# A change to a kernel

A Trainium2 kernel in raw Bass. Each change is traced through the code before it is run; then its result is given, and at the end why.

## The inputs

From the reference program:

~~~python
D_MODEL = 1024
BATCH = 1
SEQ = 256
DEPTH = 2
DEC_BATCH = 8
DEC_SEQ = 8
PAST_LEN = 2048
PAGE_SIZE = 128
N_MEM = 256
D_A = 512
K_A = 31
D_B = 1024
K_B = 4
H_B = 8
BW_B = D_B // H_B
LRU_C = 8.0
D_C = 512
H_C = 4
DH_C = D_C // H_C
N_BRANCH = 3
D_IN = 2 * D_A + 2 * D_B + D_C + N_BRANCH * D_MODEL
SPLITS = (2 * D_A, 2 * D_A + D_B, 2 * D_A + 2 * D_B, 2 * D_A + 2 * D_B + D_C)
D_FF = 2816
N_EXPERTS = 8
TOP_K = 2
D_FF_E = 2816
N_DENSE = (DEPTH + 1) // 2
N_MOE = DEPTH // 2
ALPHA = (2.0 * DEPTH) ** 0.25
BETA = (8.0 * DEPTH) ** -0.25
LN_EPS = 1e-5
kernel_name = 'hybrid_conv_rglru_memxattn_decoder_step'
~~~

The reference program's inputs, by name, type and shape:

~~~text
x_prompt: float32 [1, 256, 1024]
x_sample: float32 [8, 8, 1024]
state_conv_a: float32 [2, 8, 30, 512]
state_conv_b: float32 [2, 8, 3, 1024]
state_rglru: float32 [2, 8, 1024]
cache_mem_k: float32 [2, 8, 256, 4, 128]
cache_mem_v: float32 [2, 8, 256, 4, 128]
mem_prompt: float32 [1, 256, 1024]
w_in: float32 [2, 1024, 6656]
b_in: float32 [2, 6656]
w_conv_a: float32 [2, 31, 512]
b_conv_a: float32 [2, 512]
ln_a_g: float32 [2, 512]
ln_a_b: float32 [2, 512]
w_a_out: float32 [2, 512, 1024]
w_conv_b: float32 [2, 4, 1024]
b_conv_b: float32 [2, 1024]
w_rg_a: float32 [2, 8, 128, 128]
b_rg_a: float32 [2, 1024]
w_rg_x: float32 [2, 8, 128, 128]
b_rg_x: float32 [2, 1024]
lru_lambda: float32 [2, 1024]
w_b_out: float32 [2, 1024, 1024]
w_mem_kv: float32 [2, 1024, 1024]
w_c_out: float32 [2, 512, 1024]
w_mix_out: float32 [2, 1024, 1024]
ln1_g: float32 [2, 1024]
ln1_b: float32 [2, 1024]
w_ff_gate: float32 [1, 1024, 2816]
w_ff_up: float32 [1, 1024, 2816]
w_ff_down: float32 [1, 2816, 1024]
w_router: float32 [1, 1024, 8]
b_router: float32 [1, 8]
w_e_gate: float32 [1, 8, 1024, 2816]
w_e_up: float32 [1, 8, 1024, 2816]
w_e_down: float32 [1, 8, 2816, 1024]
ln2_g: float32 [2, 1024]
ln2_b: float32 [2, 1024]
~~~

## The kernel

This version passes the check below. Parts that the changes do not touch are left out, as marked.

~~~python
from contextlib import ExitStack
import concourse.bass as bass
from concourse import mybir
F32 = mybir.dt.float32
F32R = mybir.dt.float32r
I32 = mybir.dt.int32
U32 = mybir.dt.uint32
ALU = mybir.AluOpType
ACT = mybir.ActivationFunctionType
AX = mybir.AxisListType
P = 128
DEPTH = 2
D = 1024
KT = D // P
SEQ, DEC, DSEQ = 256, 8, 8
NSAMP = DEC * DSEQ
T = SEQ + NSAMP
TOK = [0, 128, T - 128]
DUP = 64
N_MEM = 256
D_A, K_A = 512, 31
D_B, K_B = 1024, 4
D_C, H_C = 512, 4
JA, JB, JC = D_A // P, D_B // P, D_C // P
D_IN = 2 * D_A + 2 * D_B + D_C + 3 * D
D_FF = 2816
FT = D_FF // P
NE = 8
CAP = T // 2
CAP_B = CAP - P
NO_ROW = 4096
ALPHA = (2.0 * DEPTH) ** 0.25
EPS = 1e-5
QSCALE = float(P) ** -0.5
LN_STEPS = len(TOK)
HIST = 1 + JB + 2 + JA
SLOTS = 6
E_SLOTS = 11
SPLITS = 3
AHEAD = 2
UNIT = 1024
SBUF_FIRST, SBUF_END = 16512, 229344
BANKS = 8
TURN = (2, 0, 1)
MEAN_AFTER = 2
TAIL, HEAD = T, T + NSAMP
LAST = 3
SCORES = [0, 1, 2, 3, 8, 4, 5, 6, 7, 9]
BRANCHES = [(2, "yc"), (0, "ya"), (1, "yb")]
SEG_A = K_A - 1 + DSEQ
SEG_B = K_B - 1 + DSEQ
LEN_A = K_A - 1 + SEQ + DEC * SEG_A
LEN_B = K_B - 1 + SEQ + DEC * SEG_B
_c = 0
COL = {}
# ... lines 56 to 60 left out
NCOL = _c
PAIR = 2 * UNIT
CHUNKS = [[2 * j, 2 * j + 1] for j in range(5)] + [[FT // 2 - 1]]
NJ = len(CHUNKS)
POSITIONS = []
# ... lines 66 to 69 left out
NPOS = len(POSITIONS)
HI_A, HI_B, LO_B, LO_A = slice(0, P), slice(P, CAP), slice(CAP, CAP + CAP_B), slice(CAP + CAP_B, 2 * CAP)
BOTH_B, HI = slice(P, CAP + CAP_B), slice(0, CAP)
AT = {_key: _n for _n, _key in enumerate(POSITIONS)}
MID = 3 * len(CHUNKS[0])
SLOT_OF = [1, 2, 3, 4] + (NJ - 2) * [0, 1, 2, 3, 4, 5] + [1, 2, 3, 0, 5]
RING_ROW = {_s: _n for _n, _s in enumerate(dict.fromkeys(SLOT_OF))}
E_RING = 6
SPLIT_AHEAD, LOAD_AHEAD = 5, 10
BANK_G, BANK_U, BANK_T, BANK_X, BANK_D, BANK_DB = 0, 1, 2, 3, 4, 6
XT_TILES = [(BANK_G, 0, 3), (BANK_X, 3, 3), (BANK_U, 6, 2)]
def unit_at(n):
    kind, f = POSITIONS[n]
    return {"gate": 4 * f, "up": 4 * f + 2, "down": 2 * FT + 2 * f}[kind]
def before_in_slot(m):
    q = m - 1
    while SLOT_OF[q % NPOS] != SLOT_OF[m % NPOS]:
        q -= 1
    return q
def fills_of(slot, n=NPOS):
    return sum(s == slot for s in SLOT_OF[:n])
assert len(SLOT_OF) == NPOS
assert all(m - before_in_slot(m) >= SPLIT_AHEAD for m in range(NPOS))
ZA_U, ZA_G, ZB, ZG, ZQ, ZM = 0, JA, 2 * JA, 2 * JA + JB, 2 * JA + 2 * JB, 2 * JA + 2 * JB + JC
class Tile:
    def __init__(self, bank, use):
        self.bank, self.use, self.done = bank, use, None
class Plan:
    def __init__(self):
        self.steps = 0
        self.tiles = {}
        self.next_bank = 0
        self.uses = [0] * BANKS
        self.unit_done = []
        self.unit_of = {}
        self.split = {}
    def tile(self, *key, bank=None):
        if bank is None:
            bank = self.next_bank
            self.next_bank = (bank + 1) % BANKS
        self.tiles[key] = Tile(bank, self.uses[bank])
        self.uses[bank] += 1
    def step(self, closes=(), unit=None, split=False):
        self.steps += 1
        for key in closes:
            if key not in self.tiles:
                self.tile(*key)
            self.tiles[key].done = self.steps
        if unit is not None:
            self.unit_of[unit] = len(self.unit_done)
            if split:
                self.split[len(self.unit_done)] = len(self.split)
            self.unit_done.append(self.steps)
    def rows(self, l, name, n_units):
        for n in range(6):
            self.tile(l, name, n)
        for k in range(n_units - LAST):
            self.step((), (l, name, k), split=True)
        for t in TURN:
            if t == TURN[-1]:
                for k in range(n_units - LAST, n_units - 1):
                    self.step((), (l, name, k), split=True)
            self.step([(l, name, 2 * t), (l, name, 2 * t + 1)],
                      (l, name, n_units - 1) if t == TURN[-1] else None, split=t == TURN[-1])
    def raw_unit(self, *key):
        self.unit_of[key] = len(self.unit_done)
        self.unit_done.append(self.steps)
def make_plan():
    p = Plan()
    for l in range(DEPTH):
# ... lines 140 to 147 left out
        for m in range(2):
            p.tile(l, "v", m)
# ... lines 150 to 152 left out
        for n in range(2):
            p.tile(l, "ss", n, bank=turns_of[n])
        for b in range(DEC):
            p.tile(l, "zb", b, bank=turns_of[2 + 2 * (b % 3)])
            p.tile(l, "ps", b, bank=turns_of[3 + 2 * (b % 3)])
# ... lines 158 to 165 left out
        for h in range(H_C):
            p.tile(l, "o", h)
        others = [(p.next_bank + n) % BANKS for n in range(4)]
        p.tile(l, "mean", 0, bank=others[0])
        for n in range(KT):
            p.tile(l, "g", 2, n, bank=others[(n + 1) % 4])
        p.tile(l, "var", 0, bank=others[(KT + 1) % 4])
# ... lines 173 to 206 left out
def trunk(nc, x0, x0T, chan, rows, hist, stream, router_w, router_b, experts,
# ... lines 208 to 211 left out
    with ExitStack() as ctx:
        sbuf_at = [SBUF_FIRST]
        def place(name, shape, at, dt=F32):
            return nc.alloc_sbuf_tensor_at(name, shape, dt, offset=at)
        def sb(name, shape, dt=F32):
            n = 4
            for d in shape[1:]:
                n *= d
            at = sbuf_at[0]
            sbuf_at[0] += (n + 31) // 32 * 32
            assert sbuf_at[0] <= SBUF_END, name
            return place(name, shape, at, dt)
        def sem(name):
            return ctx.enter_context(nc.semaphore(name))
        psum = ctx.enter_context(nc.psum_tensor("psum", [P, BANKS, 512], F32))
# ... lines 227 to 259 left out
        x_rows = nc.dram_tensor("x_rows", [T, D], F32, kind="Internal").ap()
        out_acc = nc.dram_tensor("out_acc", [T, D], F32, kind="Internal").ap()
        ARENA = 28248
# ... lines 263 to 265 left out
        def cut(n, a=None):
            at = off[0]
            off[0] += n
            assert off[0] <= ARENA
            v = arena[:, at:at + n]
            return v.rearrange("p (a b) -> p a b", a=a) if a else v
        def cut_r(name, n, a):
            v = place(name, [P, a, n // a], arena_at + 4 * off[0], F32R)
            off[0] += n
            assert off[0] <= ARENA
            return v
        def share(n, *names):
            at = arena_at + 4 * off[0]
            return [cut(n)] + [place(name, [P, a, c], at, F32R) for name, a, c in names]
        def blocks_of(v, a, n):
            return v[:, 0:a * n].rearrange("p (a b) -> p a b", a=a)
# ... lines 282 to 333 left out
        sg_b = cut(512)
        ys_b = arena[:, off[0] - 1024:off[0]]
        h_b = cut(512)
        rows_a = cut(D)
        off[0] = 2 * E_RING * PAIR
        wr = cut(KT * NE, KT)
        brow = cut(NE)
        lgT = cut(T)
        lg = cut(3 * NE, 3)
        top = cut(3 * 8, 3)
        topf = cut(3 * 2, 3)
        gate2 = cut(3 * 2, 3)
        den = cut(3)
        m1 = cut(3 * NE, 3)
        m2 = cut(3 * NE, 3)
        hit = cut(3 * NE, 3)
        count = cut(NE)
        nmax = cut(2)
        rows_b = lnp[:, 0, :]
        zero = place("zero", [P, 512], lnp_at + 4 * (D + 3 * CAP), F32R)
        pick = lnp[:, 1, 0:3 * CAP].rearrange("p (t c) -> p t c", t=3)
        xe = place("xe", [P, KT, 2 * CAP], xth_at, F32R)
        hT = place("hT", [P, 2, 4, 2 * CAP], xtl_at, F32R)
        xT = place("xT", [P, KT, T], xtl_at)
        e_ring = place("e_ring", [P, E_RING, 2, UNIT], ring_at)
        eps_c = sb("eps_c", [P, 1])
        stats = sb("stats", [P, 3, 2, 6])
        mv = sb("mv", [P, 3, 4])
        lamw = sb("lamw", [P, 6, DEPTH, JB])
        topi = sb("topi", [P, 3, 8], U32)
        slot_full = [sem(f"slot_full{s}") for s in range(SLOTS)]
        e_full = [sem(f"e_full{s}") for s in range(E_RING)]
        hi_e, lo_e, mm_e = sem("hi_e"), sem("lo_e"), sem("mm_e")
        sig_done, gated_done, hid_done = sem("sig_done"), sem("gated_done"), sem("hid_done")
        ht_done, hth_done, htl_done = sem("ht_done"), sem("hth_done"), sem("htl_done")
        xt_done, xeh_done, xel_done = sem("xt_done"), sem("xeh_done"), sem("xel_done")
        idx_mm, idx_done, rows_landed = sem("idx_mm"), sem("idx_done"), sem("rows_landed")
        out_moved, ys_done, turn_done, scur_done = (sem("out_moved"), sem("ys_done"), sem("turn_done"),
                                                    sem("scur_done"))
        acc_back = [sem(f"acc_back{t}") for t in range(3)]
        x_scaled, acc_in, gate_cur, ys_sum = sem("x_scaled"), sem("acc_in"), sem("gate_cur"), sem("ys_sum")
        hb_ready, hb_sum = sem("hb_ready"), sem("hb_sum")
        fetch_begun, scatter_begun = sem("fetch_begun"), sem("scatter_begun")
        xc_ready = sem("xc_ready")
        mm_done = sem("mm_done")
        evac = [sem(f"evac{b}") for b in range(BANKS)]
        x_in, par_in = sem("x_in"), sem("par_in")
        xt_in = [sem("xt_in0"), sem("xt_in1")]
        memh_ready, meml_ready = sem("memh_ready"), sem("meml_ready")
        xtl_ready, xn_ready = sem("xtl_ready"), sem("xn_ready")
        oh_ready = sem("oh_ready")
        sah_ready, sal_ready = sem("sah_ready"), sem("sal_ready")
        hgh_ready, hgl_ready = sem("hgh_ready"), sem("hgl_ready")
        lo_moved = sem("lo_moved")
        mgh_ready, mgl_ready = sem("mgh_ready"), sem("mgl_ready")
        ln_in = sem("ln_in")
        hi_done, lo_done = sem("hi_done"), sem("lo_done")
        xth_ready = sem("xth_ready")
        dhh_ready, dhl_ready = sem("dhh_ready"), sem("dhl_ready")
        hist_in, hist_small_in = sem("hist_in"), sem("hist_small_in")
        router_in = sem("router_in")
        kv_out, tail_a_out, tail_b_out, h_out, y_out = (sem("kv_out"), sem("tail_a_out"), sem("tail_b_out"),
                                                        sem("h_out"), sem("y_out"))
        const_step, const_ready = sem("const_step"), sem("const_ready")
        hist_ready = sem("hist_ready")
        tails_ready = sem("tails_ready")
        htail_ready = sem("htail_ready")
        dve_step = sem("dve_step")
        dve_placed, act_placed = sem("dve_placed"), sem("act_placed")
        spl_exp, spl_ready = sem("spl_exp"), sem("spl_ready")
        spl_ask = sem("spl_ask")
        eps_ready, bn_done, sa_lin, mg_part = sem("eps_ready"), sem("bn_done"), sem("sa_lin"), sem("mg_part")
        lg_zero, pos_read = sem("lg_zero"), sem("pos_read")
        glu_done = sem("glu_done")
        conv_b_done = sem("conv_b_done")
        conv_a_tap = sem("conv_a_tap")
        negmax = sem("negmax")
        probs = sem("probs")
        dev_ready = sem("dev_ready")
# ... lines 413 to 423 left out
        def tile_of(*key):
            return plan.tiles[key]
        def bank(*key):
            return psum[:, plan.tiles[key].bank, :]
        mem_units = [plan.unit_of[l, "mem", n] for l in range(DEPTH) for n in range(2)]
        def filled(eng, *key):
            eng.wait_ge(mm_done, plan.tiles[key].done)
        def emptied(eng, *key):
            t = plan.tiles[key]
            eng.wait_ge(evac[t.bank], t.use + 1)
        def frees(ins, *key):
            ins.then_inc(evac[plan.tiles[key].bank], 1)
        def take(eng, *key):
            t = plan.tiles[key]
            if t.use:
                eng.wait_ge(evac[t.bank], t.use)
        def weights(eng, *key):
            u = plan.unit_of[key]
            slot_wait(eng, u)
            return ring[:, u % SLOTS, :]
        def slot_wait(eng, u):
            eng.wait_ge(slot_full[u % SLOTS], 16 * (u // SLOTS + 1))
        def parts(eng, *key):
            q = plan.split[plan.unit_of[key]]
            eng.wait_ge(lo_done, q + 1)
            return wh[:, q % SPLITS, :], wl[:, q % SPLITS, :]
        split_steps = [plan.unit_done[u] for u in plan.split]
        def make_hi(act, u):
            q = plan.split[u]
            slot_wait(act, u)
            if q >= SPLITS:
                act.wait_ge(mm_done, split_steps[q - SPLITS])
            act.copy(wh[:, q % SPLITS, :], ring[:, u % SLOTS, :]).then_inc(hi_done, 1)
        def make_lo(dve, u):
            q = plan.split[u]
            dve.wait_ge(hi_done, q + 1)
            dve.tensor_tensor(wl[:, q % SPLITS, :], ring[:, u % SLOTS, :], wh[:, q % SPLITS, :].bitcast(F32),
                               ALU.subtract).then_inc(lo_done, 1)
        def last_rows(l, name, n_units):
            return plan.unit_done[plan.unit_of[l, name, n_units - LAST]]
        def near(u, step):
            return (plan.split[u] < sum(done <= step for done in split_steps) + AHEAD and
                    u < sum(done <= step for done in plan.unit_done) + 2 * AHEAD)
        def samp(v):
            return v.rearrange("p (b t) -> p b t", b=DEC)
        def seg_a(j, k, n):
            return ua[:, j, K_A - 1 + SEQ:LEN_A].rearrange("p (b s) -> p b s", b=DEC)[:, :, k:k + n]
        def seg_b(j, k, n):
            return zb[:, j, K_B - 1 + SEQ:LEN_B].rearrange("p (b s) -> p b s", b=DEC)[:, :, k:k + n]
        def col(l, name, n=0, w=1):
            c = COL[name] + n
            return par[:, l, c:c + w]
        def ring_place(m):
            r = RING_ROW[SLOT_OF[m % NPOS]]
            return e_ring[:, (n_units + 2 * r) % SLOTS // 2 if r < SLOTS // 2 else r]
        def e_landed(eng, m, i=0):
            r, wrap = SLOT_OF[m % NPOS], m // NPOS
            eng.wait_ge(e_full[r], i * (16 * fills_of(r)) + 16 * (wrap * fills_of(r) + fills_of(r, m % NPOS) + 1))
        def expert_hi(act, m, i=0):
            e_landed(act, m, i)
            if before_in_slot(m) >= 0 or m >= SPLIT_AHEAD:
                act.wait_ge(mm_e, i * NPOS + max(before_in_slot(m) + 1, 1))
            act.copy(wph[:, SLOT_OF[m % NPOS], :], ring_place(m).rearrange("p u c -> p (u c)")).then_inc(hi_e, 1)
        def expert_lo(dve, m, i=0):
            dve.wait_ge(hi_e, i * NPOS + (m + 1))
            s = SLOT_OF[m % NPOS]
            dve.tensor_tensor(wpl[:, s, :], ring_place(m).rearrange("p u c -> p (u c)"), wph[:, s, :].bitcast(F32),
                              ALU.subtract).then_inc(lo_e, 1)
        def used(eng, kind, f, i):
            eng.wait_ge(mm_e, i * NPOS + (AT[kind, f] + 1))
        def turns(eng, turn):
            eng.wait_ge(nv_ready, 1)
            nv = eng.value_load(nvi[0:1, 0:1], min_val=NE, max_val=2 * NE)
            with eng.Fori(0, nv) as i:
                n = eng.value_load(size[0:1, bass.ds(i, 1)], min_val=0, max_val=1)
                with eng.If(n > 0):
                    turn(i, True)
                with eng.Else():
                    turn(i, False)
            return nv
        def layer_norm_std(act, n, l=None, name=None, ahead=None):
            act.wait_ge(eps_ready, 1)
            act.activation(turn_top[0:1], ones[0:1, 0:1], ACT.Sqrt)
            if name:
                for c in range(2):
                    filled(act, l, name, 4 + c)
                    act.copy(lo_rows[DUP:P, 512 * c:512 * c + 512], bank(l, name, 4 + c)[0:DUP])\
                       .then_inc(lo_moved, 1)
            for m, t in enumerate(TURN):
# ... lines 513 to 523 left out
        def _(sp):
# ... lines 525 to 535 left out
            def load(m, e, i=0):
                first = e * (3 * FT) + unit_at(m % NPOS)
                sp.dma_start(ring_place(m), experts[bass.ds(first, 2)].rearrange("u p c -> p u c"))\
                  .then_inc(e_full[SLOT_OF[m % NPOS]], 16)
# ... lines 540 to 549 left out
            def expert(i, e, last):
                for m in range(LOAD_AHEAD, last):
                    sp.wait_ge(lo_e, i * NPOS + (before_in_slot(m) + 1))
                    load(m, e + 1 if m >= NPOS else e)
            def free_after(i):
                for m in range(NPOS, NPOS + SPLIT_AHEAD):
                    sp.wait_ge(lo_e, i * NPOS + before_in_slot(m) + 1)
                    sp.sem_inc(e_full[SLOT_OF[m % NPOS]], 16)
            with sp.Fori(0, NE - 1) as i:
                expert(i, i, LOAD_AHEAD + NPOS)
# ... lines 560 to 582 left out
        def _(pool):
# ... lines 584 to 639 left out
                pool.dma_start(o_b[l], tails[:, 0:216]).then_inc(tail_b_out, 16)
                pool.wait_ge(h_ready, 4 * (l + 1))
                pool.tensor_copy(tail_h[:, :, 0:1], cb[:, :, SEQ - 1:SEQ]).then_inc(htail_ready, 1)
                pool.tensor_copy(tail_h[:, :, 1:9], cb[:, :, SEQ + DSEQ - 1:T:DSEQ]).then_inc(htail_ready, 1)
                pool.wait_ge(htail_ready, 2 * (l + 1))
                pool.dma_start(o_h[l], tails[:, 216:288]).then_inc(h_out, 16)
                if l == DEPTH - 1:
                    pool.wait_ge(xn_ready, LN_STEPS * (2 * l + 1))
                    pool.dma_start(wr[:], router_w).then_inc(router_in, 16)
                    pool.dma_start(brow, router_b.partition_broadcast(P)).then_inc(router_in, 16)
                pool.wait_ge(x_ready, LN_STEPS * (2 * l + 1))
                if l < DEPTH - 1:
                    pool.dma_start(lnp[:], rows[l, 2:4].partition_broadcast(P)).then_inc(ln_in, 16)
            for t, r in ((0, 0), (1, 0), (2, DUP)):
                pool.dma_start(x_rows[TOK[t] + r:TOK[t] + P], x[r:P, t, :]).then_inc(out_moved, 16)
            pool.wait_ge(out_moved, 48)
            pool.wait_ge(xt_done, 3)
            for t in range(3):
                pool.tensor_scalar(x[:, t, :], x[:, t, :], ALPHA, None, ALU.mult).then_inc(x_scaled, 1)
            pool.wait_ge(x_scaled, 3)
            for t, r in ((0, 0), (1, 0), (2, DUP)):
                pool.dma_start(out_acc[TOK[t] + r:TOK[t] + P], x[r:P, t, :]).then_inc(acc_in, 16)
            def fetch(i):
                pool.wait_ge(idx_done, i + 1)
                pool.sem_inc(fetch_begun, 1)
                pool.indirect_dma_start(rows_a, None, x_rows, bass.IndirectOffsetOnAxis(ap=rows_in[:, 0:1], axis=0),
                                        bounds_check=T - 1, oob_is_err=False).then_inc(rows_landed, 16)
                pool.indirect_dma_start(rows_b[0:CAP_B], None, x_rows,
                                        bass.IndirectOffsetOnAxis(ap=rows_in[0:CAP_B, 1:2], axis=0),
                                        bounds_check=T - 1, oob_is_err=False).then_inc(rows_landed, 16)
            pool.wait_ge(acc_in, 48)
            pool.wait_ge(nv_ready, 1)
            nv = pool.value_load(nvi[0:1, 0:1], min_val=NE, max_val=2 * NE)
            with pool.Fori(0, nv) as i:
                fetch(i + 1)
                pool.wait_ge(ys_done, i * 2 + 2)
                pool.wait_ge(turn_done, i + 1)
                pool.wait_ge(scur_done, i + 1)
                pool.wait_ge(out_moved, i * 32 + 48)
                pool.sem_inc(scatter_begun, 1)
                pool.indirect_dma_start(out_acc, bass.IndirectOffsetOnAxis(ap=rows_out[:, 0:1], axis=0), ys_a, None,
                                        bounds_check=T - 1, oob_is_err=False, compute_op=ALU.add)\
                    .then_inc(out_moved, 16)
                pool.indirect_dma_start(out_acc, bass.IndirectOffsetOnAxis(ap=rows_out[0:CAP_B, 1:2], axis=0),
                                        ys_b[0:CAP_B], None,
                                        bounds_check=T - 1, oob_is_err=False, compute_op=ALU.add)\
                    .then_inc(out_moved, 16)
            pool.wait_ge(xt_done, nv * 3 + 3)
            pool.sem_inc(fetch_begun, 1)
            pool.dma_start(lnp[:], rows[DEPTH - 1, 2:4].partition_broadcast(P)).then_inc(ln_in, 16)
            pool.wait_ge(h_out, 16 * DEPTH)
            pool.wait_ge(kv_out, 32 * DEPTH)
            pool.wait_ge(tail_a_out, 16 * DEPTH)
            pool.wait_ge(tail_b_out, 16 * DEPTH)
        @block.scalar
        def _(act):
            def ident_bias(out, in_, bias):
                return act.activation(out, in_, ACT.Identity, bias=bias)
            queue = list(plan.split)
            def split_for(step):
                while queue and near(queue[0], step):
                    make_hi(act, queue.pop(0))
            for _ in range(10):
                act.sem_inc(act_placed, 1)
            make_hi(act, queue.pop(0))
            for k in range(KT):
                act.wait_ge(xt_in[k // 4], 16)
                act.copy(xTh[:, k], cb[:, k]).then_inc(xth_ready, 1)
                if k == 3:
                    make_hi(act, queue.pop(0))
            make_hi(act, queue.pop(0))
            split_for(tile_of(0, "za", 0).done)
            act.wait_ge(spl_ask, 1)
            act.activation(lamw[:, 1], lamw[:, 0], ACT.Exp).then_inc(spl_exp, 1)
            def scaled(out, l, name, ln, k):
                return act.activation(out, bank(l, name, k)[:, 0:T], ACT.Identity, scale=col(l, ln + "_g", k),
                                      bias=col(l, ln + "_b", k))
            def one_ahead():
                if queue:
                    make_hi(act, queue.pop(0))
            def turned_hi(l, name, ln, first):
                for k in range(KT):
                    if k % 2 == 0:
                        filled(act, l, name, k)
                        if k >= 3:
                            act.wait_ge(xtl_ready, first + k - 2)
                        frees(act.activation(xaff[:, k % 3], bank(l, name, k)[:, 0:T], ACT.Identity,
                                             scale=col(l, ln + "_g", k), bias=col(l, ln + "_b", k)), l, name, k)
                    emptied(act, l, name, k)
                    act.copy(xTh[:, k], xaff[:, k % 3]).then_inc(xth_ready, 1)
                    if k == 3:
                        split_for(tile_of(l, name, 0).done)
            def made(*key):
                split_for(tile_of(*key).done)
                filled(act, *key)
            def hidden_hi(f):
                act.copy(hidden[:, f, HEAD:2 * T], dh[:, f % 2, 0:SEQ]).then_inc(dhh_ready, 1)
                act.copy(hidden[:, f, TAIL:HEAD], dh[:, f % 2, SEQ:T]).then_inc(dhh_ready, 1)
            for l in range(DEPTH):
                for n in range(JA):
                    if n == 3:
                        for m, u in enumerate(mem_units[2 * l:2 * l + 2]):
                            slot_wait(act, u)
                            act.copy(memh[:, 4 * m:4 * m + 4].rearrange("p a b -> p (a b)"), ring[:, u % SLOTS, :])\
                                .then_inc(memh_ready, 1)
                    made(l, "za", 2 * n + 1)
# ... lines 746 to 754 left out
                for n in range(H_C):
                    made(l, "k", n)
                    frees(act.copy(kT[:, n], bank(l, "k", n)[:, 0:N_MEM]), l, "k", n)
                for n in range(2):
                    made(l, "v", n)
                    frees(act.copy(vm[:, n], bank(l, "v", n)), l, "v", n)
                def exponentials(n):
                    key = (l, "ps", n) if n < 8 else (l, "ss", n - 8)
                    split_for(tile_of(*key).done)
                    act.wait_ge(negmax, 10 * l + SCORES.index(n) + 1)
                    frees(act.activation(pp[:, n], bank(*key)[:, 0:N_MEM], ACT.Exp, bias=stat[:, 20 + n:21 + n],
                                         scale=QSCALE, accum_out=stat[:, 30 + n:31 + n]), *key)
# ... lines 767 to 785 left out
                for n in range(H_C + 1):
                    made(l, "pt", n)
                    frees(act.copy(pT[:, n], bank(l, "pt", n)), l, "pt", n)
                def gates_of(br, n, before):
                    made(l, "g", br, n)
                    if before:
                        emptied(act, l, before, n)
                    frees(act.activation(gz[:, n], bank(l, "g", br, n)[:, 0:T], ACT.Sigmoid,
                                         bias=col(l, "b_in", ZM + KT * br + n)), l, "g", br, n)
# ... lines 795 to 798 left out
                for n in range(H_C):
                    made(l, "o", n)
                    act.copy(oTh[:, n], bank(l, "o", n)[:, 0:T]).then_inc(oh_ready, 1)
                made(l, "var", 0)
                frees(act.activation(dev, bank(l, "var", 0)[:, 0:T], ACT.Sqrt, scale=1.0 / D_A,
# ... lines 804 to 810 left out
                for n in range(JA):
                    act.wait_ge(lna_done, JA * l + n + 1)
                    act.copy(sah[:, n], sa[:, n]).then_inc(sah_ready, 1)
                split_for(tile_of(l, "yc", KT - 1).done)
                act.wait_ge(spl_ready, 1)
# ... lines 816 to 843 left out
                for n in range(KT):
                    gates_of(1, n, "ya")
                    act.wait_ge(hg_ready, JB * l + n + 1)
                    act.copy(hgh[:, n], gg[:, n]).then_inc(hgh_ready, 1)
                for n in range(KT):
                    split_for(tile_of(l, "yb", n).done)
                    act.wait_ge(mg_ready, KT * l + n + 1)
                    act.copy(merged[:, n, HEAD:2 * T], mg[:, n, 0:SEQ]).then_inc(mgh_ready, 1)
                    act.copy(merged[:, n, TAIL:HEAD], mg[:, n, SEQ:T]).then_inc(mgh_ready, 1)
                split_for(last_rows(l, "mix", KT))
                layer_norm_std(act, 2 * l, l, "mix", one_ahead)
# ... lines 855 to 859 left out
                        if f >= 2:
                            emptied(act, l, "g", f - 2)
                        act.activation(dsig[:, f % 2], bank(l, "g", f)[:, 0:T], ACT.Sigmoid).then_inc(dsig_ready, 1)
                        if f:
                            split_for(tile_of(l, "u", f - 1).done)
                            emptied(act, l, "u", f - 1)
                            hidden_hi(f - 1)
                    split_for(tile_of(l, "u", FT - 1).done)
                    emptied(act, l, "u", FT - 1)
                    hidden_hi(FT - 1)
                    split_for(last_rows(l, "down", FT))
                    layer_norm_std(act, 2 * l + 1, l, "down", one_ahead)
                    turned_hi(l, "xt2", "ln2", 2 * KT)
                else:
                    for k in range(KT):
                        filled(act, l, "xt", k)
                        frees(scaled(xT[:, k], l, "xt", "ln1", k), l, "xt", k)
            expert_hi(act, 0)
            filled(act, "router")
            frees(act.copy(lgT[0:NE], bank("router")[0:NE, 0:T]), "router")
            expert_hi(act, 1)
            act.wait_ge(top_ready, 1)
            act.activation(gate2[:, :, 1], gate2[:, :, 0], ACT.Exp).then_inc(exp_ready, 1)
            def rows_hi(i, n):
                b, k, nk = XT_TILES[n]
                act.wait_ge(xt_done, i * 3 + (n + 1))
                act.copy(xe[:, k:k + nk, HI], psum[:, b, 0:nk * CAP].rearrange("p (k c) -> p k c", k=nk))\
                   .then_inc(xeh_done, 1)
            for n in range(3):
                rows_hi(0, n)
            for m in range(2, SPLIT_AHEAD):
                expert_hi(act, m)
            def turn(i, big):
                act.activation(turn_top[0:1], ones[0:1, 0:1], ACT.Sigmoid)
                if not big:
                    act.sem_inc(hb_ready, NJ)
                def gate_chunk(j):
                    w = 2 * P * len(CHUNKS[j])
                    used(act, "gate", CHUNKS[j][-1], i)
                    if big and j == 0:
                        act.wait_ge(out_moved, i * 32 + 48)
                    if big:
                        act.copy(gate_b[0:CAP_B, 0:w], psum[CAP_B:2 * CAP_B, BANK_X, 0:w])
                    act.activation((sg_e if big else h_b)[:, 0:w], psum[:, BANK_G, 0:w], ACT.Sigmoid)\
                       .then_inc(sig_done, 1)
                def up_chunk(j):
                    w = 2 * P * len(CHUNKS[j])
                    act.wait_ge(gated_done, i * NJ + (j + 1))
                    act.activation(sg_b[0:CAP_B, 0:w], gate_b[0:CAP_B, 0:w], ACT.Sigmoid)
                    used(act, "up", CHUNKS[j][-1], i)
                    act.copy(h_b[0:CAP_B, 0:w], psum[CAP_B:2 * CAP_B, BANK_T, 0:w]).then_inc(hb_ready, 1)
                def hidden_hi(j):
                    nf = 2 * len(CHUNKS[j])
                    act.wait_ge(ht_done, i * NJ + (j + 1))
                    if big:
                        act.copy(hT[:, j // (NJ - 1), 0:nf, HI_B],
                                 psum[:, BANK_U, 0:nf * CAP_B].rearrange("p (f c) -> p f c", f=nf))
                    act.copy(hT[:, j // (NJ - 1), 0:nf, HI_A],
                             psum[:, BANK_T, 0:nf * P].rearrange("p (f c) -> p f c", f=nf)).then_inc(hth_done, 1)
                for n, (kind, f) in enumerate(POSITIONS):
                    j = f // 2
                    begins, ends = f == CHUNKS[j][0], f == CHUNKS[j][-1]
                    if kind == "gate" and begins and j == NJ - 1:
                        hidden_hi(j - 1)
                    if kind == "gate" and (begins if j == 0 else ends):
                        gate_chunk(j)
                    if big and kind == "up" and ends:
                        up_chunk(j)
                    expert_hi(act, n + SPLIT_AHEAD, i)
                    if kind == "gate" and begins and 0 < j < NJ - 1:
                        hidden_hi(j - 1)
                    if n == AT["down", CHUNKS[NJ - 2][0]]:
                        rows_hi(i + 1, 0)
                        hidden_hi(NJ - 1)
                    if n == AT["down", CHUNKS[NJ - 2][-1]]:
                        rows_hi(i + 1, 1)
                        rows_hi(i + 1, 2)
                act.wait_ge(gate_cur, i + 1)
                used(act, "down", FT // 2 - 1, i)
                if big:
                    for c in range(2):
                        act.copy(ys_b[0:CAP_B, 512 * c:512 * c + 512], psum[CAP_B:2 * CAP_B, BANK_DB + c, :])
                for c in range(2):
                    act.activation(ys_a[:, 512 * c:512 * c + 512], psum[:, BANK_D + c, :], ACT.Copy,
                                   scale=gate_out[:, 0:1]).then_inc(ys_done, 1)
            turns(act, turn)
            layer_norm_std(act, 2 * DEPTH - 1)
        @block.vector
        def _(dve):
            for _ in range(24):
                dve.sem_inc(dve_placed, 1)
            steps = [0]
            def link(ins):
                steps[0] += 1
                ins.then_inc(dve_step, 1)
                dve.wait_ge(dve_step, steps[0])
            def mac(out, in0, scalar, in1):
                return dve.scalar_tensor_tensor(out=out, in0=in0, scalar=scalar, in1=in1, op0=ALU.mult, op1=ALU.add)
            def over(v, n):
                return v.unsqueeze(1).to_broadcast([P, n, v.shape[-1]])
            def spread(n, v, t):
                for c in range(2):
                    dve.bn_stats(stats[:, t, c], v[:, t, 512 * c:512 * c + 512]).then_inc(bn_done, 1)
                dve.wait_ge(bn_done, 6 * n + 2 * TURN.index(t) + 2)
                dve.bn_aggr(mv[:, t, 0:2], stats[:, t]).then_inc(var_ready, 1)
            def norm_terms(n, m):
                t = TURN[m]
                dve.wait_ge(std_ready, 3 * n + m + 1)
                link(dve.reciprocal(mv[:, t, 2:3], mv[:, t, 2:3]))
                dve.tensor_scalar(mv[:, t, 3:4], mv[:, t, 0:1], mv[:, t, 2:3], -1.0, ALU.mult, ALU.mult)\
                   .then_inc(nmr_ready, 1)
            def gain_bias(n, v, ahead=()):
                dve.wait_ge(xn_ready, 3 * (n + 1))
                dve.wait_ge(ln_in, 16 * (n + 1))
                for t in range(4):
                    if t < len(ahead):
                        split_at(*ahead[t])
                    if t < 3:
# ... lines 978 to 984 left out
                def low(k):
                    dve.wait_ge(xth_ready, first + k + 1)
                    dve.tensor_tensor(xTl[:, k], xaff[:, k % 3], xTh[:, k].bitcast(F32), ALU.subtract)\
                       .then_inc(xtl_ready, 1)
# ... lines 989 to 1022 left out
            def hidden_lo(f):
                dve.wait_ge(dhh_ready, 2 * f + 2)
                dve.tensor_tensor(hidden[:, f, 0:SEQ], dh[:, f % 2, 0:SEQ], hidden[:, f, HEAD:2 * T].bitcast(F32),
                                  ALU.subtract)
                dve.tensor_tensor(hidden[:, f, SEQ:T], dh[:, f % 2, SEQ:T], hidden[:, f, TAIL:HEAD].bitcast(F32),
                                  ALU.subtract).then_inc(dhl_ready, 1)
            queue = list(plan.split)
            def split_for(step):
                while queue and near(queue[0], step):
                    make_lo(dve, queue.pop(0))
            def split_at(*key):
                split_for(tile_of(*key).done)
# ... lines 1035 to 1104 left out
                def tap(k):
                    dve.wait_ge(conv_a_tap, K_A * l + k)
                    for j in range(JA):
                        w = col(l, "w_conv_a", K_A * j + k)
                        mac(ca[:, j, 0:SEQ], ua[:, j, k:k + SEQ], w, ca[:, j, 0:SEQ])
                        ins = mac(samp(ca[:, j, SEQ:T]), seg_a(j, k, DSEQ), w, samp(ca[:, j, SEQ:T]))
                    ins.then_inc(conv_a_tap, 1)
                def largest(n):
                    key = (l, "ps", n) if n < 8 else (l, "ss", n - 8)
                    filled(dve, *key)
                    link(dve.reduce_max(stat[:, 10 + n:11 + n], bank(*key)[:, 0:N_MEM], AX.X))
                    dve.tensor_scalar(stat[:, 20 + n:21 + n], stat[:, 10 + n:11 + n], -QSCALE, None,
                                      ALU.mult).then_inc(negmax, 1)
                def probabilities():
                    for n in range(2, 10):
                        emptied(dve, *((l, "ps", n) if n < 8 else (l, "ss", n - 8)))
                    link(dve.reciprocal(stat[:, 40:50], stat[:, 30:40]))
                    for n in range(10):
                        dve.tensor_scalar(pp[:, n], pp[:, n], stat[:, 40 + n:41 + n], None, ALU.mult)\
                           .then_inc(probs, 1)
# ... lines 1125 to 1179 left out
                def add_gated(br, yk, n, done):
                    filled(dve, l, yk, n)
                    emptied(dve, l, "g", br, n)
                    frees(dve.tensor_tensor(part[:, n % 2], bank(l, yk, n)[:, 0:T], gz[:, n], ALU.mult), l, yk, n)
                    emptied(dve, l, yk, n)
                    dve.tensor_tensor(mg[:, n], mg[:, n], part[:, n % 2], ALU.add).then_inc(done, 1)
# ... lines 1186 to 1237 left out
                def merged_lo(n):
                    dve.wait_ge(mgh_ready, 2 * (KT * l + n + 1))
                    dve.wait_ge(mg_ready, KT * l + n + 1)
                    dve.tensor_tensor(merged[:, n, 0:SEQ], mg[:, n, 0:SEQ], merged[:, n, HEAD:2 * T].bitcast(F32),
                                      ALU.subtract)
                    dve.tensor_tensor(merged[:, n, SEQ:T], mg[:, n, SEQ:T], merged[:, n, TAIL:HEAD].bitcast(F32),
                                      ALU.subtract).then_inc(mgl_ready, 1)
# ... lines 1245 to 1284 left out
            dve.memset(gate_next[:], 0.0)
            dve.memset(ys_b, 0.0)
            dve.memset(zero[:].bitcast(F32), 0.0)
            dve.memset(rows_in[:], 0)
# ... lines 1289 to 1341 left out
            def choose(i):
                dve.tensor_copy(values[:, :, 2:3], share_of[:, :, bass.ds(i, 1)])
                for t in range(3):
                    dve.tensor_scalar(pick[:, t, :], iota[:], slot[:, t, bass.ds(i, 1)], None,
                                      ALU.is_equal).then_inc(pick_ready, 1)
            def rows_chosen(i, chosen):
                dve.wait_ge(idx_mm, i + 1)
                dve.tensor_copy(rows_in[:, 0:1], chosen[:, 0:1])
                dve.tensor_copy(rows_in[0:CAP_B, 1:2], chosen[0:CAP_B, 3:4])
                dve.tensor_copy(gate_next[:, 0:1], chosen[:, 2:3])
                dve.tensor_copy(gate_next[0:CAP_B, 1:2], chosen[0:CAP_B, 5:6])
                dve.tensor_scalar(rows_next[:, 0:1], chosen[:, 1:2], float(NO_ROW), None, ALU.add)
                dve.tensor_scalar(rows_next[0:CAP_B, 1:2], chosen[0:CAP_B, 4:5], float(NO_ROW), None,
                                  ALU.add).then_inc(idx_done, 1)
            def rows_lo(i, n):
                b, k, nk = XT_TILES[n]
                dve.wait_ge(xeh_done, i * 3 + (n + 1))
                turned = psum[:, b, 0:nk * CAP].rearrange("p (k c) -> p k c", k=nk)
                dve.tensor_tensor(xe[:, k:k + nk, LO_B], turned[:, :, P:CAP], xe[:, k:k + nk, HI_B].bitcast(F32),
                                  ALU.subtract)
                dve.tensor_tensor(xe[:, k:k + nk, LO_A], turned[:, :, 0:P], xe[:, k:k + nk, HI_A].bitcast(F32),
                                  ALU.subtract).then_inc(xel_done, 1)
# ... lines 1364 to 1371 left out
            def turn(i, big):
                def gate_chunk(j):
                    w = 2 * P * len(CHUNKS[j])
                    dve.wait_ge(sig_done, i * NJ + (j + 1))
                    if big:
                        dve.tensor_tensor(gate_b[0:CAP_B, 0:w], psum[0:CAP_B, BANK_X, 0:w], gate_b[0:CAP_B, 0:w],
                                          ALU.add)
                    sg = sg_e if big else h_b
                    dve.tensor_tensor(sg[:, 0:w], psum[:, BANK_G, 0:w], sg[:, 0:w], ALU.mult)\
                       .then_inc(gated_done, 1)
# ... lines 1382 to 1399 left out
                def hidden_lo(j):
                    nf = 2 * len(CHUNKS[j])
                    dve.wait_ge(hth_done, i * NJ + (j + 1))
                    if big:
                        dve.tensor_tensor(hT[:, j // (NJ - 1), 0:nf, LO_B],
                                          psum[:, BANK_U, 0:nf * CAP_B].rearrange("p (f c) -> p f c", f=nf),
                                          hT[:, j // (NJ - 1), 0:nf, HI_B].bitcast(F32), ALU.subtract)
                    dve.tensor_tensor(hT[:, j // (NJ - 1), 0:nf, LO_A],
                                      psum[:, BANK_T, 0:nf * P].rearrange("p (f c) -> p f c", f=nf),
                                      hT[:, j // (NJ - 1), 0:nf, HI_A].bitcast(F32), ALU.subtract).then_inc(htl_done, 1)
                for n, (kind, f) in enumerate(POSITIONS):
                    j = f // 2
                    begins, ends = f == CHUNKS[j][0], f == CHUNKS[j][-1]
                    if n == AT["gate", 2]:
                        dve.tensor_copy(gate_out[:], gate_next[:]).then_inc(gate_cur, 1)
                        dve.tensor_copy(rows_out[:], rows_next[:]).then_inc(scur_done, 1)
                        dve.wait_ge(gate_cur, i + 1)
                        dve.wait_ge(scur_done, i + 1)
                        rows_chosen(i + 1, psum[:, BANK_X, 0:6])
                    if kind == "gate" and begins and j == NJ - 1:
                        hidden_lo(j - 1)
                    if kind == "gate" and (begins if j == 0 else ends):
                        gate_chunk(j)
                    if kind == "up" and ends:
                        up_chunk(j)
                    expert_lo(dve, n + SPLIT_AHEAD, i)
                    if n == 0:
                        dve.wait_ge(idx_done, i + 1)
                        choose(i + 1)
                    if kind == "gate" and begins and 0 < j < NJ - 1:
                        hidden_lo(j - 1)
                    if n == AT["down", CHUNKS[NJ - 2][0]]:
                        rows_lo(i + 1, 0)
                        hidden_lo(NJ - 1)
                    if n == AT["down", CHUNKS[NJ - 2][-1]]:
                        rows_lo(i + 1, 1)
                        rows_lo(i + 1, 2)
                if big:
                    dve.wait_ge(ys_done, i * 2 + 2)
                    for c in range(2):
                        dve.tensor_tensor(ys_b[0:CAP_B, 512 * c:512 * c + 512], psum[0:CAP_B, BANK_DB + c, :],
                                          ys_b[0:CAP_B, 512 * c:512 * c + 512], ALU.add).then_inc(ys_sum, 1)
                    dve.wait_ge(ys_sum, i * 2 + 2)
                    dve.tensor_scalar(ys_b[0:CAP_B], ys_b[0:CAP_B], gate_out[0:CAP_B, 1:2], None, ALU.mult)
                else:
                    dve.sem_inc(hb_sum, NJ)
                    dve.sem_inc(ys_sum, 2)
                dve.memset(turn_end[:], 0.0).then_inc(turn_done, 1)
            turns(dve, turn)
            n = 2 * DEPTH - 1
            dve.wait_ge(ln_in, 16 * (n + 1))
            for t in TURN:
                dve.wait_ge(acc_back[t], 16)
                spread(n, x, t)
            for m, t in enumerate(TURN):
                dve.wait_ge(var_ready, 3 * n + m + 1)
                dve.scalar_tensor_tensor(out=x[:, t, :], in0=x[:, t, :], scalar=mv[:, t, 0:1], in1=lnp[:, 0, :],
                                         op0=ALU.subtract, op1=ALU.mult).then_inc(xc_ready, 1)
                dve.wait_ge(std_ready, 3 * n + m + 1)
                link(dve.reciprocal(mv[:, t, 2:3], mv[:, t, 2:3]))
                dve.wait_ge(xc_ready, m + 1)
                mac(x[:, t, :], x[:, t, :], mv[:, t, 2:3], lnp[:, 1, :]).then_inc(x_ready, 1)
        @block.tensor
        def _(pe):
            def product(out, lhs, rhs, k, n, **kw):
                return pe.matmul(out, lhs, rhs, start=(k == 0), stop=(k == n - 1), **kw)
            def step(ins):
                ins.then_inc(mm_done, 1)
            def blocks(key, hi, lo, width, kt=KT, unit=None, turned=None):
                h, low = (v.rearrange("p (k n) -> p k n", n=P) for v in (unit or parts(pe, *key)))
                take(pe, *key)
                for k in range(kt):
                    if turned is not None:
                        pe.wait_ge(xtl_ready, turned + k + 1)
                    out = bank(*key)[:, 0:width]
                    pe.matmul(out, h[:, k], hi[:, k], start=(k == 0), stop=False)
                    pe.matmul(out, h[:, k], lo[:, k], start=False, stop=False)
                    ins = pe.matmul(out, low[:, k], hi[:, k], start=False, stop=(k == kt - 1))
                step(ins)
# ... lines 1479 to 1510 left out
            def turn_x(l, name, n):
                for m, t in enumerate(TURN):
                    pe.wait_ge(xn_ready, 3 * (n - 1) + m + 1)
                    for k in range(KT):
                        if m == 0:
                            take(pe, l, name, k)
                        ins = pe.transpose(bank(l, name, k)[:, TOK[t]:TOK[t] + P], x[:, t, P * k:P * k + P],
                                           ident[:])
                        if m == 2:
                            step(ins)
# ... lines 1521 to 1656 left out
            def choose(i, chosen):
                pe.wait_ge(pick_ready, i * 3 + 3)
                for t in range(3):
                    product(chosen[:, 0:3], pick[:, t, 0:P], values[:, t, :], t, 3)
                for t in range(3):
                    ins = product(chosen[0:CAP_B, 3:6], pick[:, t, P:CAP], values[:, t, :], t, 3)
                ins.then_inc(idx_mm, 1)
            def rows_turned(i, n):
                b, k0, nk = XT_TILES[n]
                pe.wait_ge(rows_landed, i * 32)
                for k in range(k0, k0 + nk):
                    c = CAP * (k - k0)
                    pe.transpose(psum[:, b, c:c + P], rows_a[:, P * k:P * k + P], ident[:])
                for k in range(k0, k0 + nk):
                    c = CAP * (k - k0)
                    ins = pe.transpose(psum[:, b, c + P:c + CAP], rows_b[0:CAP_B, P * k:P * k + P],
                                       ident[0:CAP_B, 0:CAP_B])
                ins.then_inc(xt_done, 1)
# ... lines 1675 to 1683 left out
            def turn(i, big):
                def split_of(kind, f, n, at):
                    m = AT[kind, f]
                    pe.wait_ge(lo_e, at + (m + n))
                    s = SLOT_OF[m]
                    return [v[:, s:s + n].rearrange("p s (u c) -> p (s u) c", u=2) for v in (wph, wpl)]
                def triple(out, hi, lo, h, low, first, final):
                    pe.matmul(out, hi, h, start=first, stop=False, skip_group_check=True)
                    pe.matmul(out, lo, h, start=False, stop=False, skip_group_check=True)
                    return pe.matmul(out, hi, low, start=False, stop=final, skip_group_check=True)
                def packed(bank_b, cs, both, hi, h, low, first, final):
                    pe.matmul(psum[0:2 * CAP_B, bank_b, cs], both, h, start=first, stop=final, skip_group_check=True)
                    return pe.matmul(psum[0:CAP_B, bank_b, cs], hi, low, start=False, stop=final,
                                     skip_group_check=True)
# ... lines 1698 to 1710 left out
                def into_b(kind, j, b, at):
                    n = len(CHUNKS[j])
                    h, low = split_of(kind, CHUNKS[j][0], n, at)
                    for k in range(KT):
                        ks = slice(P * k, P * k + P)
                        ins = packed(b, slice(0, 2 * P * n), xe[:, k, BOTH_B], xe[:, k, HI_B], h[:, :, ks],
                                     low[:, :, ks], k == 0, k == KT - 1)
                    ins.then_inc(mm_e, n)
                def clear_down():
                    for c in range(2):
                        pe.matmul(psum[:, BANK_D + c, :], zero[:, 0:P], zero[:], start=True, stop=False,
                                  skip_group_check=True)
                        if big:
                            pe.matmul(psum[0:2 * CAP_B, BANK_DB + c, :], zero[:, 0:2 * CAP_B], zero[:], start=True,
                                      stop=False, skip_group_check=True)
                def down(f, at, hidden):
                    h, low = split_of("down", f, 1, at)
                    for u in range(2):
                        th = hidden[:, 2 * (f % 2) + u]
                        final = f == FT // 2 - 1 and u == 1
                        for c in range(2):
# ... lines 1732 to 1734 left out
                            if big:
                                ins = packed(BANK_DB + c, slice(0, 512), th[:, BOTH_B], th[:, HI_B], h[:, u, cs],
                                             low[:, u, cs], False, final)
                    ins.then_inc(mm_e, 1)
                def turn_hidden(nf, at):
                    pe.wait_ge(hid_done, at)
                    for n in range(nf):
                        ins = pe.transpose(psum[:, BANK_T, P * n:P * n + P], h_e[:, P * n:P * n + P], ident[:])
                    if big:
                        for n in range(nf):
                            ins = pe.transpose(psum[:, BANK_U, CAP_B * n:CAP_B * n + CAP_B],
                                               h_b[0:CAP_B, P * n:P * n + P], ident[0:CAP_B, 0:CAP_B])
                    ins.then_inc(ht_done, 1)
# ... lines 1748 to 1797 left out
def _blocks(w):
    k, n = w.shape
    return w.reshape(k // P, P, n // P, P).transpose(2, 1, 0, 3).reshape(n // P, P, k)
def _halves(w):
    return w.reshape(4, P, 4, 2, P).transpose(2, 1, 3, 0, 4).reshape(4, P, UNIT)
def _ffn(gate, up, down):
    import numpy as np
    g, u = (_blocks(a).reshape(FT // 2, 2, P, UNIT) for a in (gate, up))
    return np.concatenate([np.concatenate([g, u], 1).reshape(2 * FT, P, UNIT), down.reshape(FT, P, UNIT)])
# ... lines 1807 to 1822 left out
def _channels(v):
    import numpy as np
    v = np.moveaxis(v, -1, 1)
    return v.reshape(DEPTH, v.shape[1] // P, P, -1).transpose(0, 2, 1, 3).reshape(DEPTH, P, -1)
def kernel(**inputs):
# ... lines 1828 to 1850 left out
    args = [nc.dram_tensor(n, v.shape, F32, kind="ExternalInput").ap() for n, v in arrays.items()]
    args += [nc.dram_tensor(n, s, F32, kind="ExternalOutput").ap() for n, s in outs.items()]
# ... lines 1853 to 1863 left out
~~~

## The check

Each version is built for the chip and then run in the instruction-level simulator with its race detector on. The run must end, and the outputs must be finite and agree with the reference within bounds. A version can fail by a data race, a semaphore race, a deadlock, NaN or inf, wrong values, a read of memory that it has not written, or a refusal by the build. The simulator fills memory that was never written with NaN and refuses most reads of bytes that still belong to an earlier tile.

## Change 1, to the kernel above

~~~diff
--- before.py
+++ after.py
@@ -373,6 +373,7 @@
         acc_back = [sem(f"acc_back{t}") for t in range(3)]
         x_scaled, acc_in, gate_cur, ys_sum = sem("x_scaled"), sem("acc_in"), sem("gate_cur"), sem("ys_sum")
         hb_ready, hb_sum = sem("hb_ready"), sem("hb_sum")
+        yb_moved = sem("yb_moved")
         fetch_begun, scatter_begun = sem("fetch_begun"), sem("scatter_begun")
         xc_ready = sem("xc_ready")
         mm_done = sem("mm_done")
@@ -673,13 +674,14 @@
             with pool.Fori(0, nv) as i:
                 fetch(i + 1)
                 pool.wait_ge(ys_done, i * 2 + 2)
-                pool.wait_ge(turn_done, i + 1)
                 pool.wait_ge(scur_done, i + 1)
                 pool.wait_ge(out_moved, i * 32 + 48)
                 pool.sem_inc(scatter_begun, 1)
                 pool.indirect_dma_start(out_acc, bass.IndirectOffsetOnAxis(ap=rows_out[:, 0:1], axis=0), ys_a, None,
                                         bounds_check=T - 1, oob_is_err=False, compute_op=ALU.add)\
                     .then_inc(out_moved, 16)
+                pool.wait_ge(turn_done, i + 1)
+                pool.sem_inc(scatter_begun, 1)
                 pool.indirect_dma_start(out_acc, bass.IndirectOffsetOnAxis(ap=rows_out[0:CAP_B, 1:2], axis=0),
                                         ys_b[0:CAP_B], None,
                                         bounds_check=T - 1, oob_is_err=False, compute_op=ALU.add)\
@@ -938,7 +940,10 @@
                 used(act, "down", FT // 2 - 1, i)
                 if big:
                     for c in range(2):
-                        act.copy(ys_b[0:CAP_B, 512 * c:512 * c + 512], psum[CAP_B:2 * CAP_B, BANK_DB + c, :])
+                        act.copy(ys_b[0:CAP_B, 512 * c:512 * c + 512], psum[CAP_B:2 * CAP_B, BANK_DB + c, :])\
+                           .then_inc(yb_moved, 1)
+                else:
+                    act.sem_inc(yb_moved, 2)
                 for c in range(2):
                     act.activation(ys_a[:, 512 * c:512 * c + 512], psum[:, BANK_D + c, :], ACT.Copy,
                                    scale=gate_out[:, 0:1]).then_inc(ys_done, 1)
@@ -1435,7 +1440,7 @@
                         rows_lo(i + 1, 1)
                         rows_lo(i + 1, 2)
                 if big:
-                    dve.wait_ge(ys_done, i * 2 + 2)
+                    dve.wait_ge(yb_moved, i * 2 + 2)
                     for c in range(2):
                         dve.tensor_tensor(ys_b[0:CAP_B, 512 * c:512 * c + 512], psum[0:CAP_B, BANK_DB + c, :],
                                           ys_b[0:CAP_B, 512 * c:512 * c + 512], ALU.add).then_inc(ys_sum, 1)
~~~

### Trace

1. The hunks, in order.
- A new semaphore `yb_moved`.
- Pool loop: `turn_done` moves from before both scatters to between them, and a second `scatter_begun` increment goes ahead of the `ys_b` scatter.
- Scalar end of turn: each `ys_b` copy from `BANK_DB + c` (banks 6, 7) increments `yb_moved`; a small turn adds 2 by `sem_inc`.
- Vector end of a big turn: `ys_done` is replaced by `yb_moved` at the same value, `i * 2 + 2`.

2. Does `yb_moved` count right? A big turn gives 1 + 1, a small one 2. Turn 0 asks 2, turn 5 asks 12, turn 15 asks 32: each is the exact total through that turn. Could a later turn's increment fill a missing one? Scalar reaches turn i+1's increments only after `used(act, "down", ...)` for that turn, which needs vector's `lo_e` from turn i+1, issued after its turn i wait. The increments of turn i are therefore the last that can meet it. Closed.

3. A small turn's `act.sem_inc(yb_moved, 2)` is a sequencer action and says nothing about running copies. Does any reader take it for data? Vector waits on `yb_moved` only under `if big:`, where the increments ride on the copies. Closed by that branch.

4. Does vector read finished bytes in a big turn? Scalar writes `ys_b[0:32]` in two halves of 512 (CAP = 160, CAP_B = 32). Vector waits for both, then reads `psum[0:CAP_B, BANK_DB + c, :]` and `ys_b`. The matmuls into banks 6 and 7 are covered because scalar waited on `mm_e` before its copies. Operands are one PSUM and one SBUF tensor, as before.

5. Scalar may now read `BANK_D + c` while vector reads `BANK_DB + c`. Do they collide? BANK_D is 4 and 5, BANK_DB is 6 and 7. The Trainium skill's PSUM page puts the collision at the same bank and quadrant, so different banks are clear. Scalar writes `ys_a` while vector writes `ys_b`; both buffers were sources of two scatters in flight together, so each must hold its own data. The placement of `ys_a` is in left-out lines.

6. What else hung on vector's old `ys_done` wait? Scalar's `ys_a` activations read `gate_out`, which vector overwrites at `AT["gate", 2]` of turn i+1. Before that, vector's `gate_chunk(0)` waits `sig_done >= (i+1) * NJ + 1`, raised by a scalar activation queued behind both `ys_a` writes; scalar's queue is strict FIFO. A small turn never had the old wait, so this chain carried it already.

7. Could PE clear banks 4 and 5 too early, having relied on `ys_sum` implying `ys_done`? PE's waits are partly left out. In a small turn `dve.sem_inc(ys_sum, 2)` comes without any `ys_done` wait, while scalar still reads bank 4 and 5. So `ys_sum` could never cover that clear by itself.

8. Scatter a without `turn_done`: which bytes does it read? `ys_a` comes from scalar under `ys_done >= 2i + 2`. `rows_out` comes from vector under `scur_done >= i + 1`; its next write is in turn i+1. Its target `out_acc` is guarded by `out_moved >= 32i + 48`: turn 0 needs the 48 of the three row stores, turn 1 needs 80, turn 15 needs 528. All named. The rewrite of `rows_out` and `ys_a` in a following small turn depends on left-out waits; both scatters are issued no later than before.

9. Scatter b reads `ys_b` after vector's scaling; `turn_done >= i + 1` still stands before it, on the `memset` queued behind that scaling. Scatters a and b overlap in flight as in the earlier code, and they carry different rows of one expert's choice.

10. Can `out_moved` be met early? Scatter a of turn i adds 16 sooner, giving 32i + 64, and b gives 32i + 80. Scalar's big-turn wait for turn i+1 needs 32i + 80, so both must be full. Turn i+1's scatter a needs `ys_done` from after that wait. Closed.

11. `scatter_begun` now reaches 2 per turn. Does a wait count it as 1? No printed line waits on it; the bulk of PE's turn and part of SP are left out. `fetch_begun` is likewise only incremented, once even before the final `lnp` load, which suggests a carrier for waits. This stays the open point.

12. Deadlock: pool holds at `turn_done` with scatter a already issued; vector's end needs `yb_moved` from scalar, which needs `mm_e` and `gate_cur` of the same turn. None needs scatter b of that turn. No cycle.

13. Nothing printed breaks. The riskiest new access is scatter a's early read of `ys_a` and `rows_out`, closed by `pool.wait_ge(ys_done, i * 2 + 2)` and `pool.wait_ge(scur_done, i + 1)`. The leftover doubt is an unseen waiter on `scatter_begun`. A pass is forecast.

Verdict before the run: it passes the check (chance of passing: 84 in 100).

### Result

The version passed the check. It also gave the right result on a Trainium2 chip.

## Why change 1 passed

A near version failed with a semaphore race:

~~~text
SemaphoreRace: Activation (I-3709) increments semaphore 140:yb_moved from 2 to 4 and is not ordered after DVE (I-6901)'s wait for it >= 2, which can be met by Activation (I-3702) (incremented it to 1), Activation (I-3703) (incremented it to 2) and also by this update: on hardware the wait may pass after either.
~~~

From that version to this one:

~~~diff
--- before.py
+++ after.py
@@ -896,5 +896,4 @@
                 if not big:
                     act.sem_inc(hb_ready, NJ)
-                    act.sem_inc(yb_moved, 2)
                 def gate_chunk(j):
                     w = 2 * P * len(CHUNKS[j])
@@ -944,4 +943,6 @@
                         act.copy(ys_b[0:CAP_B, 512 * c:512 * c + 512], psum[CAP_B:2 * CAP_B, BANK_DB + c, :])\
                            .then_inc(yb_moved, 1)
+                else:
+                    act.sem_inc(yb_moved, 2)
                 for c in range(2):
                     act.activation(ys_a[:, 512 * c:512 * c + 512], psum[:, BANK_D + c, :], ACT.Copy,
~~~

The change could most easily have broken in the new count: a big turn waits for `yb_moved` at `i * 2 + 2`, and a small turn must add 2 for a vector engine that does not wait in it. The rule, from the message, is that an increment able to meet a wait must be one the wait counts, or be ordered after that wait or after the increments it counts.

In the near version `act.sem_inc(yb_moved, 2)` stood at the top of scalar's turn, beside `act.sem_inc(hb_ready, NJ)`. Nothing there waits for vector's previous turn, nor for the previous turn's two copies to finish. The message shows it: after a big turn's two copies raised the count to 2, the next turn's increment "from 2 to 4" was not ordered after DVE's wait for 2, and no wait ordered it after those copies' increments either.

In the passing version the increment sits in the `else:` after `act.wait_ge(gate_cur, i + 1)` and `used(act, "down", FT // 2 - 1, i)`. Vector raises `gate_cur` at `AT["gate", 2]` of that same turn, behind the earlier turn's `yb_moved` wait in its queue. The `used` wait adds a second chain through PE's `lo_e` wait.

The early scatter reads `ys_a` and `rows_out`; `ys_done` and `scur_done` still precede it, and `turn_done` still precedes the `ys_b` scatter. The simulator and the chip both passed.

The trace in hindsight. The forecast was right. Step 2 decided it: it asked whether a later turn's increment could fill a missing one, and closed that through `used(act, "down", ...)` and `lo_e`. The nearer line, `act.wait_ge(gate_cur, i + 1)`, it did not name there. Step 8 names the wrong guard for turn 0: the 48 in `out_moved` counts the stores to `x_rows`, and the first writes of `out_acc` are covered by `pool.wait_ge(acc_in, 48)` before the loop. Step 10 relied on scalar's big-turn wait; in a small turn pool's own `out_moved` wait orders the next scatter. Steps 5, 7, 8 and 11 rested partly on left-out lines, and step 9's claim of different rows was not shown. The pass settles step 11's doubt: the doubled `scatter_begun` broke no wait in the runs made.

To carry over. When a branch that does no work raises a semaphore only to keep a per-turn count, check that the increment comes after a wait which the other engine can satisfy only after its previous turn's wait on that semaphore, or after the increments which that wait counted.
